# A change to a kernel

A Trainium2 kernel in Tile. Each change is traced through the code before it is run; then its result is given, and at the end why.

## The inputs

From the reference program:

~~~python
D_MODEL = 1024
BATCH = 1
SEQ = 1024
DEPTH = 2
N_MIXERS = 3
EXPAND = 2
D_INNER = EXPAND * D_MODEL
GLA_HEADS = 4
GLA_DK = D_MODEL // GLA_HEADS
GLA_DV = D_INNER // GLA_HEADS
GLA_RANK = 16
GLA_GATE_NORM = 16.0
GLA_CHUNK = 64
DSA_HEADS = 16
DSA_HEAD_DIM = D_INNER // DSA_HEADS
IDX_HEADS = 8
IDX_DIM = 64
TOPK_MAX = 256
Q_BLOCK = 128
ATTN_SCALE = DSA_HEAD_DIM ** -0.5
INDEX_SCALE = (IDX_HEADS ** -0.5) * (IDX_DIM ** -0.5)
CONV_WIDTH = 31
ROPE_THETA = 500000.0
DSA_ROT_DIM = DSA_HEAD_DIM // 4
IDX_ROT_DIM = IDX_DIM // 4
PLE_DIM = 256
ALPHA = (2 * DEPTH) ** 0.25
BETA = (8 * DEPTH) ** -0.25
NORM_EPS = 1e-5
GLA_IN = 2 * GLA_HEADS * GLA_DK + 2 * D_INNER + GLA_RANK
DSA_IN = 2 * D_INNER + 2 * DSA_HEAD_DIM + IDX_HEADS * IDX_DIM + IDX_DIM + IDX_HEADS
CONV_IN = 3 * D_INNER
kernel_name = 'hybrid_gla_dsa_conformer_deepnorm'
_drawn_inputs = setup_inputs
def setup_inputs(seed: int = 0) -> dict:
    key = jax.random.key(seed)
    ks = jax.random.split(key, 24)
    n_gla = len(range(0, DEPTH, N_MIXERS))
    n_dsa = len(range(1, DEPTH, N_MIXERS))
    n_conv = len(range(2, DEPTH, N_MIXERS))
    def normal(k, shape, scale):
        return jax.random.normal(k, shape, jnp.float32) * scale
    x = normal(ks[0], (BATCH, SEQ, D_MODEL), 1.0)
    p = normal(ks[1], (DEPTH, BATCH, SEQ, PLE_DIM), 1.0)
    offsets = jax.random.randint(ks[2], (BATCH, 1), 0, 1024, dtype=jnp.int32)
    positions = offsets + jnp.arange(SEQ, dtype=jnp.int32)[None, :]
    return {
        'x': x,
        'p': p,
        'positions': positions,
        'gla_w_in': normal(ks[3], (n_gla, D_MODEL, GLA_IN), D_MODEL ** -0.5),
        'gla_w_a2': normal(ks[4], (n_gla, GLA_RANK, GLA_HEADS * GLA_DK), GLA_RANK ** -0.5),
        'gla_b_a': normal(ks[5], (n_gla, GLA_HEADS * GLA_DK), 0.1),
        'gla_gn_g': 1.0 + normal(ks[6], (n_gla, D_INNER), 0.02),
        'gla_w_out': normal(ks[7], (n_gla, D_INNER, D_MODEL), BETA * D_INNER ** -0.5),
        'dsa_w_in': normal(ks[8], (n_dsa, D_MODEL, DSA_IN), D_MODEL ** -0.5),
        'dsa_w_out': normal(ks[9], (n_dsa, D_INNER, D_MODEL), BETA * D_INNER ** -0.5),
        'conv_w_in': normal(ks[10], (n_conv, D_MODEL, CONV_IN), D_MODEL ** -0.5),
        'conv_dw_w': normal(ks[11], (n_conv, CONV_WIDTH, D_INNER), CONV_WIDTH ** -0.5),
        'conv_dw_b': normal(ks[12], (n_conv, D_INNER), 0.02),
        'conv_ln_g': 1.0 + normal(ks[13], (n_conv, D_INNER), 0.02),
        'conv_ln_b': normal(ks[14], (n_conv, D_INNER), 0.02),
        'conv_w_out': normal(ks[15], (n_conv, D_INNER, D_MODEL), BETA * D_INNER ** -0.5),
        'ln_g': 1.0 + normal(ks[16], (DEPTH, D_MODEL), 0.02),
        'ln_b': normal(ks[17], (DEPTH, D_MODEL), 0.02),
        'ple_w': normal(ks[18], (DEPTH, PLE_DIM, D_MODEL), 0.5 * PLE_DIM ** -0.5),
        'ple_gate_w': normal(ks[19], (DEPTH, D_MODEL, D_MODEL), D_MODEL ** -0.5),
    }
def setup_inputs(seed=0):
    import zlib
    import numpy as np
    out = dict(_drawn_inputs(seed))
    spreads = {}
    factors = {'gla_w_a2': 2.724, 'gla_b_a': 6.041, 'gla_gn_g': 8.0}
    for name, (base, spread) in spreads.items():
        noise = np.random.default_rng([zlib.crc32(name.encode()), seed]).standard_normal(out[name].shape)
        drawn = base * np.exp(spread * noise) if base else spread * noise
        out[name] = __import__('jax').numpy.asarray(drawn.astype(out[name].dtype))
    for name, factor in factors.items():
        out[name] = (out[name] * factor).astype(out[name].dtype)
    return out
~~~

## The kernel

This version passes the check below. Parts that the changes do not touch are left out, as marked.

~~~python
import heapq
import math
from contextlib import ExitStack
import concourse.bass as bass
import concourse.tile as tile
from concourse import mybir
from concourse._compat import with_exitstack
F32 = mybir.dt.float32
F32R = mybir.dt.float32r
BF16 = mybir.dt.bfloat16
F16 = mybir.dt.float16
I32 = mybir.dt.int32
U8 = mybir.dt.uint8
AF = mybir.ActivationFunctionType
OP = mybir.AluOpType
PSUM = bass.MemoryType.PSUM
D = 1024
L = 1024
NH = 2
HT = 512
NK = 8
GH = 4
ALPHA = 4.0 ** 0.25
EPS = 1e-5
# ... lines 25 to 36 left out
IDX_FREQ = HEAD_FREQ[0::2]
class NotReady(Exception):
    pass
class Flow:
    def __init__(self, nc):
        self.pe = nc.tensor
# ... lines 43 to 49 stand in the diff
        self.pe.transpose(out, in_, ident)
        self.now += 0.109
    def at(self, t, fn):
        heapq.heappush(self.heap, (t, self.n, fn))
        self.n += 1
    def after(self, dt, fn):
        self.at(self.now + dt, fn)
    def chain(self, *steps):
        (_, first), rest = steps[0], steps[1:]
        first()
        if rest:
            self.after(rest[0][0], lambda: self.chain((0, rest[0][1]), *rest[1:]))
    def req(self, *have):
        if not all(have):
            raise NotReady
    def ordered(self, steps):
        count = [0]
        def wrap(i, f):
            def g():
                self.req(count[0] == i)
                f()
                count[0] += 1
            return g
        return [wrap(i, f) for i, f in enumerate(steps)]
    def one(self, late):
        t, _, fn = heapq.heappop(self.heap)
        try:
            fn()
            return True
        except NotReady:
            late.append((max(t, self.now) + 0.3, fn))
            return False
    def put_back(self, late):
        for t, fn in late:
            self.at(t, fn)
    def pace(self):
        late = []
        while self.heap and self.heap[0][0] <= self.now:
# ... lines 88 to 91 left out
    def need(self, have):
        late = []
        while not have():
            if self.one(late):
                self.put_back(late)
                late = []
        self.put_back(late)
    def drain(self):
        late = []
        while self.heap:
            if self.one(late):
                self.put_back(late)
                late = []
        assert not late
    def run(self, *gens):
        for g in gens:
            for _ in g:
                self.pace()
class Weights:
# ... lines 111 to 113 left out
        self.due = 0.0
        self.staged, self.parts = {}, {}
# ... lines 116 to 118 left out
    def step(self):
        if self.ns >= min(self.nu + 2, len(self.seq)):
            return False
        n, i = self.ns, self.part
        if i == 0:
            self.loads(n + 1)
            self.parts[n] = tuple(self.pool.tile([128, 1024], F32R, tag=t, name=t, bufs=4) for t in ("whi", "wlo"))
        st = self.staged[n]
        hi, lo = self.parts[n]
        c = slice((i % 2) * 512, (i % 2) * 512 + 512)
        if i < 2:
            self.nc.scalar.activation(hi[:, c], st[:, c], AF.Copy)
        else:
            self.nc.vector.tensor_sub(lo[:, c], st[:, c], hi[:, c].bitcast(F32))
        self.part = (i + 1) % 4
        if i == 3:
            self.staged.pop(n)
            self.ns += 1
            self.loads(self.ns + 2)
        return True
    def loads(self, upto):
        while self.nd < min(upto, len(self.seq)):
            st = self.pool.tile([128, 1024], F32, tag="wst", name="wst", bufs=2)
            self.nc.sync.dma_start(st, self.seq[self.nd][1])
            self.staged[self.nd] = st
            self.nd += 1
# ... lines 145 to 150 left out
class Background:
    def __init__(self):
        self.gen, self.gap, self.due = None, 0.0, 0.0
    def set(self, gen, gap):
        self.gen, self.gap = gen, gap
# ... lines 156 to 159 left out
    def step(self):
        try:
            next(self.gen)
        except StopIteration:
            self.gen = None
# ... lines 165 to 168 left out
def trunk_kernel(ctx, tc, x_tok, x_T, p_T, pos, freq, g_q, g_k, g_v, g_z, g_a, g_a2, g_ba, g_gn, g_o,
# ... lines 170 to 172 left out
    fl = Flow(nc)
    mm, after, chain = fl.mm, fl.after, fl.chain
    cp = ctx.enter_context(tc.tile_pool(name="cp", bufs=1))
    wp = ctx.enter_context(tc.tile_pool(name="wp", bufs=1))
    xp = ctx.enter_context(tc.tile_pool(name="xp", bufs=1))
    dp = ctx.enter_context(tc.tile_pool(name="dp", bufs=1, space=bass.MemoryType.DRAM))
    ctx.enter_context(tc.manual_schedule())
    def open_pool(stack, name, **kw):
        return stack.enter_context(tc.tile_pool(name=name, bufs=1, reuse_waits="tile", **kw))
# ... lines 182 to 195 left out
    for half in range(NH):
# ... lines 197 to 213 left out
    def last_outs(half):
        return [((6, 7), ch) for ch in range(2)] if half == 0 else [((7,), ch) for ch in range(2)]
    def do_keys(outs):
        return [(("do", j, ch), d_o[j // 2, ch, j % 2]) for js, ch in outs for j in js]
    dq = lambda h: (("dq", h), d_q[h])
    dz = lambda h: (("dz", h), d_z[h])
    for half in range(NH):
# ... lines 221 to 229 left out
    W = Weights(nc, wp, seq)
    bg = Background()
    fl.pacers += [W.pace, bg.pace]
    negs = cp.tile([128, 128], F32, name="negs")
    iota = negs.bitcast(I32)
    pool.iota(iota, pattern=[[1, 128]], base=0, channel_multiplier=-1)
    ident = cp.tile([128, 128], F32, name="ident")
    dve.tensor_scalar(ident, iota, 0.0, None, op0=OP.is_equal)
    cmask = cp.tile([128, 128], U8, name="cmask")
    dve.tensor_scalar(cmask, iota, 0.0, None, op0=OP.is_ge)
# ... lines 240 to 246 stand in the diff
    kflip = cp.tile([128, 8], F32, name="kflip")
    pool.iota(kflip, pattern=[[128, 8]], base=-254, channel_multiplier=1, allow_small_or_imprecise_dtypes=True)
    ba = cp.tile([128, 8], F32, name="ba")
    gn = cp.tile([128, 16], F32, name="gn")
    lngb = cp.tile([128, 2, 2, 8], F32, name="lngb")
    fq = cp.tile([128, 4], F32, name="fq")
# ... lines 253 to 262 left out
    bias_t = {T: cp.tile([128, 128 * T + 128], BF16, name=f"bias{T}") for T in range(4)}
    x2s = dp.tile([NK, 128, L], F32, name="x2s")
    rope_s = dp.tile([4, 128, L], F32, name="rope_s")
    kv_s = dp.tile([6, 128, HT], F32, name="kv_s")
# ... lines 267 to 270 left out
    def lo_part(lo, src, hi):
        dve.tensor_sub(lo, src, hi.bitcast(F32))
    def split(hi, lo, src, done=None):
        def second():
            lo_part(lo, src, hi)
            if done:
                done()
        chain((0, lambda: act.activation(hi, src, AF.Copy)), (0.9, second))
    def x_tile():
        return xp.tile([128, HT], F32R, tag="x", name="x", bufs=18)
    class XT:
        def __init__(self):
            self.t = [None] * NK
        def put(self, k, src, alloc=None):
# ... lines 285 to 292 left out
        st = xp.tile([128, HT], F32, tag="xst", name="xst", bufs=2)
# ... lines 294 to 297 left out
        ps = pbank()
# ... lines 299 to 310 left out
        st = wp.tile([128, NK, 16], F32, tag="wsm", name="wsm")
# ... lines 312 to 320 left out
        ps = pbank()
# ... lines 322 to 388 left out
    def v_phase(u, X):
        h = u["h"]
        banks = [pbank(), pbank()] + [pp.tile([128, 512], F32, tag="U", name="U", bufs=2) for _ in range(2)]
        for c in range(4):
            hi, lo = W.take(("v", h, c))
            for t in range(4):
# ... lines 395 to 403 left out
                if c == 3:
                    vh, vl = t2k("v", F32R), t2k("v", F32R)
# ... lines 406 to 442 left out
    def core_steps(u):
        h, half = u["h"], u["half"]
# ... lines 445 to 447 left out
        u["ss"] = lp.tile([128, 4], F32, tag="ss", name="ss", bufs=2)
        u["rs"] = lp.tile([128, 4], F32, tag="rs", name="rs", bufs=2)
        st = {}
# ... lines 451 to 454 left out
        def make_S(c):
            parts = [[lp.tile([128, 512], F32R, tag=f"S{n}{d}", name="S") for n in "hl"] for d in range(2)]
            def high(d):
                return lambda: act.activation(parts[d][0], R[h][:, d], AF.Copy, scale=Dt[:, d, c:c + 1])
            def low(d):
                def f():
                    dve.scalar_tensor_tensor(parts[d][1], R[h][:, d], Dt[:, d, c:c + 1], parts[d][0].bitcast(F32),
                                             op0=OP.mult, op1=OP.subtract)
                    if d:
                        st["S", c] = parts
                        st["made", c] = True
                return f
            chain((0, high(0)), (0.6, high(1)), (0.5, low(0)), (0.6, low(1)))
        def s1(c):
            def f():
                cs = slice(c * 128, c * 128 + 128)
                if c == 0 and half:
                    make_S(0)
                tr = pp.tile([128, 3, 128], F32, tag="tr", name="tr")
                for d in range(2):
                    mm(tr[:, 0], k[:, d, cs], q[:, d, cs], d == 0, d == 1)
                if makes_state(c):
                    for d in range(2):
                        fl.transpose(tr[:, 1 + d], k[:, d, cs], ident)
                Af = Afs[c % 2]
                Ah = lp.tile([128, 128], F32R, tag="Ah", name="Ah", bufs=2)
                Al = lp.tile([128, 128], F32R, tag="Al", name="Al", bufs=2)
                kh = lp.tile([128, 2, 128], F32R, tag="kh", name="kh")
                kl = lp.tile([128, 2, 128], F32R, tag="kl", name="kl")
                def a():
                    dve.copy_predicated(Af, cmask, tr[:, 0])
                    if makes_state(c):
                        act.activation(kh, tr[:, 1:3], AF.Copy)
                def b():
                    if makes_state(c):
                        lo_part(kl, tr[:, 1:3], kh)
                        st["kt", c] = kh, kl
                    act.activation(Ah, Af, AF.Copy)
                def d_():
                    lo_part(Al, Af, Ah)
                    st["A", c] = Ah, Al
                chain((0, a), (0.6, b), (0.7, d_))
            return f
        def s2(c):
            def f():
                if not makes_state(c):
                    return
                fl.req(("kt", c) in st, v[c] is not None, not has_state(c) or ("made", c) in st)
                kh, kl = st.pop(("kt", c))
                vh, vl = v[c]
                for d in range(2):
                    ps = pp.tile([128, 512], F32, tag="U", name="U", bufs=2)
                    mm(ps, kh[:, d], vh, True, False)
                    mm(ps, kh[:, d], vl, False, False)
                    mm(ps, kl[:, d], vh, False, True)
                    if has_state(c):
                        dve.scalar_tensor_tensor(R[h][:, d], R[h][:, d], Dt[:, d, c:c + 1], ps,
# ... lines 512 to 519 stand in the diff
                cs = slice(c * 128, c * 128 + 128)
                fl.req(("A", c) in st, v[c] is not None, not has_state(c) or ("S", c) in st)
                Ah, Al = st.pop(("A", c))
                vh, vl = v[c]
                ps = pp.tile([128, 512], F32, tag="o", name="o")
                ops = [(Ah, vh), (Al, vh), (Ah, vl)]
                if has_state(c):
                    for d, (sh, sl) in enumerate(st.pop(("S", c))):
                        ops += [(qh[:, d, cs], sh), (ql[:, d, cs], sh), (qh[:, d, cs], sl)]
                for i, (l, r) in enumerate(ops):
                    mm(ps, l, r, i == 0, i == len(ops) - 1)
                ot = lp.tile([128, 512], F32, tag="ot", name="ot", bufs=2)
                dve.tensor_copy(ot, ps)
# ... lines 533 to 543 stand in the diff
                    fl.transpose(ps[:, b], ot[:, b * 128:b * 128 + 128], ident)
# ... lines 545 to 559 stand in the diff
            ps = pbank()
            n = 0
            for b in range(nb):
                uh, ul = U(t, b)
                hi, lo = parts[b // 2]
                ws = slice((b % 2) * 512, (b % 2) * 512 + 512)
                for l, r in ((uh, hi), (uh, lo), (ul, hi)):
                    mm(ps, l, r[:, ws], n == 0, n == 3 * nb - 1)
                    n += 1
                if b < nb - 1:
                    yield
            ys = y[:, t, ch * 512:ch * 512 + 512]
            if rs is not None:
                dve.scalar_tensor_tensor(ys, ps, rs[:, t:t + 1], ys, op0=OP.mult, op1=OP.add)
            else:
                dve.tensor_add(ys, ps, ys)
            if norm is not None:
                norm(t)
            yield
    def out_phase(u, y, norm=None):
        def U(t, b):
            fl.need(lambda: u["u"][t] is not None)
# ... lines 582 to 588 stand in the diff
            st = xp.tile([128, HT], F32, tag="xst", name="xst", bufs=2)
            nc.sync.dma_start(st, p_T[layer, k, :, half * HT:half * HT + HT])
            ph, pl = alloc(), alloc()
            after(3.0, lambda ph=ph, pl=pl, st=st: split(ph, pl, st))
            P.append((ph, pl))
        return P
    def norm_steps(y, np_):
# ... lines 596 to 599 left out
        def norm(t):
            def power():
                pool.tensor_scalar(rstd[:, t:t + 1], mv[:, t, 1:2], EPS, 1.0, op0=OP.add, op1=OP.mult)
                pool.tensor_tensor(rstd[:, t:t + 1], rstd[:, t:t + 1], mhalf[:, :1], op=OP.pow)
# ... lines 604 to 608 left out
            def apply():
                dve.tensor_scalar(y[:, t], y[:, t], mv[:, t, 0:1], rstd[:, t:t + 1],
                                  op0=OP.subtract, op1=OP.mult)
                f_done[t] = True
            chain((0, stats), (2.0, apply))
        return norm, f_done
    def tail(layer, Pt, y, y_done, final, tp, xps, x_alloc, tmp, turned=None):
        ple = [tp.tile([128, 4, HT], F32, tag="z", name="ple", bufs=2) for _ in range(2)]
        X1 = [None] * NK
        X = XT()
        def xpose(k):
            fl.need(lambda: all(y_done))
            ps = xps()
            for t in range(4):
                fl.transpose(ps[:, t * 128:t * 128 + 128], y[:, t, k * 128:k * 128 + 128], ident)
            X1[k] = tp.tile([128, HT], F32, tag="v", name="x1", bufs=8)
# ... lines 625 to 627 left out
        for c in range(2):
            hi, lo = W.take(("p", layer, c))
            for b in range(4):
                ps = pbank()
                n = 0
                for k in range(2):
                    ph, pl = Pt[k]
                    bs = slice(k * 512 + b * 128, k * 512 + b * 128 + 128)
                    for l, r in ((hi, ph), (hi, pl), (lo, ph)):
                        mm(ps, l[:, bs], r, n == 0, n == 5)
# ... lines 638 to 644 stand in the diff
                    yield
                    xpose(2 * b + 1)
                    yield
        if turned is not None:
            turned.append(True)
        for b in range(NK):
            def ev(ps, b=b):
                sg = tmp()
                def gated():
                    dve.tensor_mul(sg, sg, ple[b // 4][:, b % 4])
# ... lines 655 to 657 left out
            yield from fm_block(("t", layer, b), X, ev)
    def rope_tables():
        pi, pf, r, kk = (t.rearrange("p d t -> p (d t)") for t in R)
        s = pi
        nc.sync.dma_start(pi.bitcast(I32), bass.AP(tensor=pos.tensor, offset=pos.offset, ap=[[0, 128], [1, L]]))
        yield
        yield
        dve.tensor_copy(pf, pi.bitcast(I32))
        for i in range(2):
            dve.tensor_scalar(r, pf, fq[:, 2 * i:2 * i + 1], None, op0=OP.mult)
            yield
            dve.tensor_scalar(kk, r, 1.0 / (2.0 * math.pi), MAGIC, op0=OP.mult, op1=OP.add)
            dve.tensor_scalar(kk, kk, -MAGIC, None, op0=OP.add)
            for c in TWO_PI:
                yield
                dve.scalar_tensor_tensor(r, kk, -c, r, op0=OP.mult, op1=OP.add)
            dve.tensor_scalar(r, r, 3.1415925, -3.1415925, op0=OP.min, op1=OP.max)
            yield
            act.activation(s, r, AF.Sin)
            act.activation(kk, r, AF.Sin, scale=0.5)
            act.activation(kk, kk, AF.Square)
            yield
            yield
            dve.tensor_scalar(s, s, fq[:, 2 * i + 1:2 * i + 2], None, op0=OP.mult)
            dve.tensor_scalar(kk, kk, -2.0, 1.0, op0=OP.mult, op1=OP.add)
            yield
            nc.sync.dma_start(rope_s[2 * i + 1], s)
            nc.sync.dma_start(rope_s[2 * i], kk)
            yield
            yield
# ... lines 688 to 700 left out
    def small_head(half, X, f32t, alloc, qalloc, tmp, spsum, kih, kil, res):
        hs = slice(half * HT, half * HT + HT)
# ... lines 703 to 719 left out
        def weights():
            pt = spsum()
# ... lines 722 to 740 left out
    def small_kv(half, X, f32t, alloc, tmp, spsum, kh, kl, vh, vl, res):
        hs = slice(half * HT, half * HT + HT)
        ch, sh = alloc(F32), alloc(F32)
        nc.sync.dma_start(ch[0:32], rope_s[0, 0:32, hs])
        nc.sync.dma_start(sh[0:32], rope_s[1, 0:32, hs])
        kf, vf = f32t(), f32t()
        def ev_k(ps):
            def done():
                res["k"] = True
            act.activation(kf, ps, AF.Copy)
            rope(kf[0:32], ch[0:32], sh[0:32], swap_h, tmp, lambda: split(kh, kl, kf, done))
        yield from fm_block(("dk",), X, ev_k)
        def ev_v(ps):
            def turn():
                pt = spsum()
                for t in range(4):
                    fl.transpose(pt[:, t * 128:t * 128 + 128], vf[:, t * 128:t * 128 + 128], ident)
                def done():
                    res["v"] = True
                split(vh, vl, pt, done)
            chain((0, lambda: act.activation(vf, ps, AF.Copy)), (1.2, turn))
        yield from fm_block(("dv",), X, ev_v)
    def index_steps(T, sc, res, kih, kil, ipsum, rtile):
        n = (T + 1) * 128
        t = T % 4
        def step(i, a):
            def f():
                fl.req(res["q"][i] is not None, "w" in res, "ki" in res)
                e = min(n - a, 512)
                e2 = max(e, 256)
                ps = ipsum()
                q = res["q"][i][:, t * 128:t * 128 + 128]
                mm(ps[:, :e2], q, kih[:, a:a + e2], True, False)
                mm(ps[:, :e2], q, kil[:, a:a + e2], False, True)
                r = rtile()
                w = res["w"][:, t, i:i + 1]
                d = sc[:, a:a + e]
                def add():
                    if i == 0:
                        dve.tensor_scalar(d, r[:, :e], w, None, op0=OP.mult)
                    else:
                        dve.scalar_tensor_tensor(d, r[:, :e], w, d, op0=OP.mult, op1=OP.add)
                    if i == 7 and a + 512 >= n:
                        dve.copy_predicated(sc[:, n - 128:], fmask, negs)
                chain((0, lambda: act.activation(r[:, :e], ps[:, :e], AF.Relu)), (0.8, add))
            return f
        return fl.ordered([step(i, a) for i in range(8) for a in range(0, n, 512)])
    def topk_steps(Ts, scs, sp, junk, tmp, on_act=()):
# ... lines 789 to 825 left out
        for b in range(30, -1, -1):
# ... lines 827 to 833 left out
            for j in on_act if b else ():
                n = scs[j].shape[1]
                act.activation(junk()[:, :n], scs[j], AF.Sign, bias=cand[:, j:j + 1].bitcast(F32),
# ... lines 837 to 847 left out
        for j in range(nt):
            n = scs[j].shape[1]
# ... lines 850 to 853 left out
            dve.tensor_scalar(rem[:, j:j + 1], cnt[:, j:j + 1], -1.0, float(TOPK), op0=OP.mult, op1=OP.add)
            e = tmp()[:, :n]
            c = tmp()[:, :n]
            dve.tensor_scalar(e, scs[j], th, None, op0=OP.is_equal)
            yield
            dve.tensor_tensor_scan(c, e, e, 0.0, op0=OP.add, op1=OP.max)
            yield
            dve.scalar_tensor_tensor(c, c, rem[:, j:j + 1], e, op0=OP.is_le, op1=OP.mult)
            yield
            dve.scalar_tensor_tensor(c, scs[j], th, c, op0=OP.is_gt, op1=OP.add)
            yield
            dve.tensor_scalar(bias_t[Ts[j]], c, -1.0, HIDE, op0=OP.add, op1=OP.mult)
            yield
    def causal_bias(T):
        n = 128 * T
        if n:
            pool.memset(bias_t[T][:, :n], 0.0)
        dve.tensor_scalar(bias_t[T][:, n:n + 128], fmask, -HIDE, None, op0=OP.mult)
    def spread(steps, start, length):
        for i, f in enumerate(steps):
# ... lines 874 to 886 stand in the diff
                    W.loads(W.ns + 2)
                    wah = narrow(g_a, 16, lp.tile([128, 1024], F32R, tag="e2", name="wah"))
                    if half == 0:
                        nc.sync.dma_start(ba, g_ba)
                        nc.sync.dma_start(gn, g_gn)
                        nc.sync.dma_start(lngb, ln_gb)
# ... lines 893 to 913 stand in the diff
            for t in range(4):
                pool.tensor_scalar(y[:, t], y[:, t], ALPHA, 0.0, op0=OP.mult, op1=OP.add)
        if half == 0:
            for T in range(2):
                causal_bias(T)
        for h, u in enumerate(units):
            if h == 0:
                fl.run(v_phase(u, X))
                for _ in feeder:
                    pass
                ps = narrow_mm(X, u.pop("wah"))
                A = t2k("ah", F32R, 4), t2k("ah", F32R, 4)
# ... lines 926 to 932 stand in the diff
                        if i == 3:
                            fl.need(lambda: ready)
                            g_phase(u, A)
                        yield
                fl.run(first_z(), qk_phase(u, X))
                load_y()
                if half == 0:
                    bg.finish()
            else:
                fl.need(lambda: "w2" in u)
                g_phase(u, A)
                fl.run(v_phase(u, X), qk_phase(u, X))
            bulk, n = [], 0
            if h:
                bulk.append(out_phase(units[h - 1], y))
                n += 4
            if h < GH - 1:
                g_load(h + 1)
# ... lines 951 to 963 stand in the diff
            bg.finish()
        def gate_x(k):
            if k < 4:
                return t2k("u", F32R), t2k("u", F32R)
            if k < 6:
                return tuple(lp.tile([128, 512], F32R, tag=f"S{n}{k - 4}", name="S") for n in "hl")
            if k == 6:
                gate_x.q = [lp.tile([128, 2, HT], F32R, tag=t, name=t) for t in ("qh", "ql")]
            return tuple(t[:, k - 6] for t in gate_x.q)
        X = XT()
        def final(b, t, X=X, hs=hs):
            nc.sync.dma_start(x2s[b, :, hs], t)
            X.put(b, t)
        fl.run(tail(0, Pt, y, y_done, final, lp, ups, gate_x,
                    lambda: lp.tile([128, HT], F32, tag="uf", name="sg", bufs=2)))
        if half == 0:
            alloc = lambda dt=F32R: t2k("v", dt)
            zz = [lp.tile([128, 4, HT], F32, tag="z", name="zz", bufs=2) for _ in range(2)]
            zi = iter([zz[i // 4][:, i % 4] for i in range(8)])
            f32t = lambda: next(zi)
            tmp = lambda: lp.tile([128, HT], F32, tag="uf", name="rt", bufs=2)
            res = {}
            kih, kil = alloc(), alloc()
            fl.run(small_head(0, X, f32t, alloc, lambda: t2k("u", F32R), tmp, ups, kih, kil, res))
            kh, kl, vh, vl = alloc(), alloc(), alloc(), alloc()
            scs = [sc0[:, 0:384], sc0[:, 384:896]]
# ... lines 990 to 996 stand in the diff
            bg.set(topk_steps([2, 3], scs, cp, lambda: lp.tile([128, 512], BF16, tag="tkj", name="tkj"),
                              lambda: lp.tile([128, HT], F16, tag="tk", name="tk", bufs=2)), 3.0)
        else:
            fl.drain()
    layer0.close()
    ctx1 = ctx.enter_context(ExitStack())
    l1 = open_pool(ctx1, "l1")
    pp = open_pool(ctx1, "pp1", space=PSUM)
    psum[:] = [pp, 2]
    for T in range(4, 8):
        bias_t[T] = l1.tile([128, 128 * T + 128], BF16, name=f"bias{T}")
    kT = [l1.tile([128, L], F32R, name=f"kT{i}") for i in range(2)]
    vT = [l1.tile([128, 8, 128], F32R, name=f"vT{i}") for i in range(2)]
    tabs = [l1.tile([32, HT], F32, name=f"tab{i}") for i in range(2)]
    scp = ExitStack()
    sp = open_pool(scp, "sc")
    scs = [sp.tile([128, 128 * T + 128], F32, name=f"sc{T}") for T in range(4, 8)]
    def spsum():
        return pp.tile([128, 512], F32, tag="S", name="S", bufs=3)
    def small_tile(tag, dt=F32, bufs=2):
        return l1.tile([128, HT], dt, tag=tag, name=tag, bufs=bufs)
    tmp1 = lambda: small_tile("uf")
    tmp2 = lambda: small_tile("rt")
    def q_phase(st, h, X):
        def ev(ps):
            qf = small_tile("qf")
            fl.need(lambda: h < 3 or st.get(("A", h - 3)) == 3)
# ... lines 1024 to 1026 left out
            act.activation(qf, ps, AF.Copy)
            rope(qf[0:32], tabs[0], tabs[1], swap_h, tmp2, lambda: split(qh, ql, qf, done))
        yield from fm_block(("dq", h), X, ev)
    def dz_phase(st, h, X):
        def ev(ps):
            fl.need(lambda: h < 3 or ("u", h - 3, 1) in st)
# ... lines 1033 to 1038 left out
    def load_x2(X, y, half):
# ... lines 1040 to 1045 left out
        X.y = y()
        st = load(0)
        for k in range(NK):
            nxt = load(k + 1) if k + 1 < NK else None
# ... lines 1050 to 1055 left out
        ps = pbank()
# ... lines 1057 to 1060 left out
    def attend(st, h, half, ap):
        stats = lambda n: ap.tile([128, 1], F32, tag="st" + n, name="st" + n, bufs=8)
        def get(*keys):
            fl.req(*(k in st for k in keys))
            return [st[k] for k in keys]
        def A(t):
            def f():
                T = 4 * half + t
                n = 128 * T + 128
                (qh, ql), = get(("q", h))
                fl.req(h < 2 or st["tr"] >= (h - 1) * len(trs))
                st["A", h] = t
                ts_ = slice(t * 128, t * 128 + 128)
                P = ap.tile([128, n], F32, tag=f"P{t}", name="P", bufs=2)
                mx, sm = stats("m"), stats("s")
                lim = 3.0e38
                for a in range(0, n, 512):
# ... lines 1078 to 1080 left out
                    for i, (l, r) in enumerate(((qh, kT[0]), (qh, kT[1]), (ql, kT[0]))):
                        mm(ps[:, :e2], l[:, ts_], r[:, a:a + e2], i == 0, i == 2)
                    dve.tensor_tensor_reduce(P[:, a:a + e], ps[:, :e], bias_t[T][:, a:a + e], op0=OP.add, op1=OP.min,
                                             scale=-ATTN_SCALE, scalar=lim, accum_out=mx)
                    lim = mx
                def scaled():
                    dve.reciprocal(sm, sm)
                    pool.tensor_scalar(P, P, sm, 0.0, op0=OP.mult, op1=OP.add)
# ... lines 1089 to 1093 left out
        def tr(p, j2):
            def f():
                Ps = get(*(("P", h, 2 * p + a) for a in range(2)))
                fl.req(st["tr"] - st["pv"] < 2 + half, st["tr"] - st["ev"] < 2)
                st["tr"] += 1
                pt = pp.tile([128, 2, 2, 128], F32, tag="pt", name="pt", bufs=2)
# ... lines 1100 to 1109 stand in the diff
                    st["PT", h, p, j2] = ph, pl
                    st["ev"] += 1
                split(ph, pl, pt.rearrange("p j a s -> p j (a s)"), done)
            return f
        def pv(p, j2, last):
            def f():
                (ph, pl), *z = get(("PT", h, p, j2), *([("z", h)] if last else []))
                fl.req(h < 6 - half or st["out"] >= h - (5 - half))
                st["pv"] += 1
                if p == 0 and j2 == 0:
                    st["o", h] = pp.tile([128, HT], F32, tag="o", name="o")
                    st["uhl", h] = tuple(ap.tile([128, HT], F32R, tag="u", name="u", bufs=12 - 2 * half)
                                         for _ in range(2))
                o = st["o", h]
                ps = slice(p * 256, p * 256 + 256)
                for jj in range(2):
                    j = 2 * j2 + jj
                    for i, (l, r) in enumerate(((vT[0], ph), (vT[0], pl), (vT[1], ph))):
                        mm(o[:, ps], l[:, j], r[:, jj], j == 0 and i == 0, last and jj == 1 and i == 2)
                if last:
# ... lines 1130 to 1133 left out
                    dve.scalar_tensor_tensor(uf[:, ps], o[:, ps], 0.5, z[0][:, ps], op0=OP.mult, op1=OP.mult)
                    after(0.6, lambda: split(uh[:, ps], ul[:, ps], uf[:, ps], done))
# ... lines 1136 to 1141 left out
        return [fl.ordered(x) for x in ([A(t) for t in range(4)], trs, pvs)]
    def dsa_out(st, js, ch, y, norm=None):
        parts = [W.take(("do", j, ch)) for j in js]
        def U(t, b):
# ... lines 1146 to 1151 left out
    def gate_tiles(tp):
        for tag, bufs in (("z", 3), ("qf", 2), ("rt", 2)):
            for _ in range(bufs):
                yield small_tile(tag, F32R, bufs)
        for _ in range(2):
            yield x_tile()
        while True:
            yield tp.tile([128, HT], F32R, tag="gx", name="gx", bufs=7)
    ixp = ExitStack()
    ip = open_pool(ixp, "ip")
    alloc = lambda dt=F32R: ip.tile([128, HT], dt, tag="v", name="v", bufs=4)
    f32t = lambda: ip.tile([128, HT], F32, tag="zf", name="zf", bufs=3)
    kI = [ip.tile([128, L], F32R, name=f"kI{i}") for i in range(2)]
    for i in range(2):
        nc.sync.dma_start(kI[i][:, 0:HT].bitcast(F32), kv_s[i])
    nb = slice(HT, L)
    res, st = {}, {}
    fl.run(small_head(1, X, f32t, alloc, lambda: ip.tile([128, HT], F32R, tag="u", name="qi", bufs=8), tmp2,
                      spsum, kI[0][:, nb], kI[1][:, nb], res))
    for i in range(2):
        nc.sync.dma_start(kT[i][:, 0:HT].bitcast(F32), kv_s[2 + i])
        nc.sync.dma_start(vT[i][:, 0:4].rearrange("p t d -> p (t d)").bitcast(F32), kv_s[4 + i])
    rt = lambda: ip.tile([128, HT], F32, tag="rt", name="rt", bufs=3)
    steps = [f for T in range(4, 8) for f in index_steps(T, scs[T - 4], res, kI[0], kI[1], spsum, rt)]
    spread(steps, fl.now + 2.0, 50.0)
    v0, v1 = (vT[i][:, 4:].rearrange("p t d -> p (t d)") for i in range(2))
    fl.run(small_kv(1, X, f32t, alloc, tmp2, spsum, kT[0][:, nb], kT[1][:, nb], v0, v1, res))
    X = XT()
    for _ in load_x2(X, lambda: xp.tile([128, 4, D], F32, tag="y", name="y"), 0):
        fl.now += 0.5
        fl.pace()
    y = X.y
    fl.run(q_phase(st, 0, X), dz_phase(st, 0, X), q_phase(st, 1, X))
    fl.drain()
    ixp.close()
    for half in range(NH):
        hs = slice(half * HT, half * HT + HT)
        atp = ExitStack()
# ... lines 1190 to 1196 stand in the diff
        S = [attend(st, h, half, ap) for h in range(16)]
        core = 11.2 if half else 4.7
        start = fl.now
        spread(S[0][0], start, 3.0)
        start += 1.0
        for h in range(16):
            outs = slot_outs(half, h)
            n = (h + 2 < 16) + (h + 1 < 16) + sum(len(js) for js, _ in outs)
            dur = n * B + core
            A_next = S[h + 1][0] if h + 1 < 16 else []
            _, trs, pvs = S[h]
# ... lines 1208 to 1211 left out
        for h in range(16):
# ... lines 1213 to 1217 left out
            fl.run(*bulk)
            for js, ch in slot_outs(half, h):
                fl.run(dsa_out(st, js, ch, y))
        Pt = load_p(1, half, lambda: small_tile("q", F32R, 6))
        norm, y_done = norm_steps(y, l1)
        for js, ch in last_outs(half):
            fl.run(dsa_out(st, js, ch, y, norm if ch else None))
        fl.drain()
# ... lines 1226 to 1231 left out
        tail_gen = tail(1, Pt, y, y_done, lambda b, t, hs=hs: nc.sync.dma_start(out[b * 128:(b + 1) * 128, hs], t),
                        tp, spsum, lambda k: (next(gx), next(gx)), tmp1, turned)
        if half == 0:
            X = XT()
            feeder = load_x2(X, lambda: xp.tile([128, 4, D], F32, tag="y", name="y"), 1)
            due = [fl.now + 8.0]
            def feed_more(now):
# ... lines 1239 to 1246 left out
        fl.drain()
# ... lines 1248 to 1309 left out
~~~

## The check

Each version is built for the chip and then run in the instruction-level simulator with its race detector on. The run must end, and the outputs must be finite and agree with the reference within bounds. A version can fail by a data race, a semaphore race, a deadlock, NaN or inf, wrong values, a read of memory that it has not written, or a refusal by the build. The simulator fills memory that was never written with NaN and refuses most reads of bytes that still belong to an earlier tile. Tile gives a tile its slot at its first write; tiles of one tag take their slots in the order in which the code first writes them, while other ready work may be reordered; a deadlock over slots is found when the kernel is built. The race detector takes semaphore waits and drains, with what follows from them, as order. Queue order serves between TensorE's matmuls and transposes, except in the row-tile case below; on another engine it does not order a compute instruction's write after an earlier compute instruction's read, whatever the distance. It also counts as data races, when nothing orders them, two engines on one PSUM bank and 32-partition quadrant, reads included; two matmuls from different row tiles of one tiling mode into one bank and quadrant; and two Pool instructions in which different Q7 cores both read or both write the same 16 partitions, the cores being counted from each operand's start partition. A wait on an engine's compute instruction covers its earlier compute instructions. Most reads of SBUF or PSUM bytes last written under another tensor's name are refused, padding included.

## Change 1, to the kernel above

~~~diff
--- before.py
+++ after.py
@@ -43,7 +43,7 @@
         self.now, self.n, self.heap, self.pacers = 0.0, 0, [], []
     def mm(self, out, lhsT, rhs, start, stop):
         n = out.shape[-1] if len(out.shape) == 2 else math.prod(out.shape[1:])
-        slow = lhsT.dtype == F32 or n < 256
+        slow = lhsT.dtype != BF16 and (lhsT.dtype == F32 or n < 256)
         self.pe.matmul(out, lhsT, rhs, start=start, stop=stop)
         self.now += n * (4 if slow else 1) / 2400.0
     def transpose(self, out, in_, ident):
@@ -240,7 +240,7 @@
     fmask = cp.tile([128, 128], U8, name="fmask")
     dve.tensor_scalar(fmask, iota, 0.0, None, op0=OP.is_gt)
     pool.memset(negs, NEG)
-    zeros = cp.tile([128, 128], F32, name="zeros")
+    zeros = cp.tile([128, 128], BF16, name="zeros")
     pool.memset(zeros, 0.0)
     mhalf = cp.tile([128, 4], F32, name="mhalf")
     dve.memset(mhalf, -0.5)
@@ -512,8 +512,6 @@
                                                  op0=OP.mult, op1=OP.add)
                     else:
                         dve.tensor_copy(R[h][:, d], ps)
-                if c < 3:
-                    after(1.6, lambda: make_S(c + 1))
             return f
         def s3(c):
             def f():
@@ -533,11 +531,14 @@
                 junk = lp.tile([128, 512], BF16, tag="junk", name="junk")
                 act.activation(junk, ps, AF.Square, accum_out=u["ss"][:, c:c + 1])
                 st["o", c] = ot
+                u["late"] = c == 3
+                if c < 3:
+                    after(0.3, lambda: make_S(c + 1))
             return f
         def s4(c):
             def f():
                 cs = slice(c * 128, c * 128 + 128)
-                fl.req(("o", c) in st, "z" in u)
+                fl.req(("o", c) in st, "z" in u, h == 0 or u["prev"].get("out", 0) > c)
                 ot = st.pop(("o", c))
                 ps = pp.tile([128, 4, 128], F32, tag="oT", name="oT")
                 for b in range(4):
@@ -545,15 +546,15 @@
                 uf = lp.tile([128, 4, 128], F32, tag="uf", name="uf", bufs=2)
                 uh, ul = t2k("u", F32R), t2k("u", F32R)
                 def done():
+                    rc = slice(c, c + 1)
+                    pool.tensor_scalar(u["rs"][:, rc], u["ss"][:, rc], 1.0 / 512.0, EPS, op0=OP.mult, op1=OP.add)
+                    pool.tensor_tensor(u["rs"][:, rc], u["rs"][:, rc], mhalf[:, rc], op=OP.pow)
                     u["u"][c] = uh, ul
-                    if c == 3:
-                        pool.tensor_scalar(u["rs"], u["ss"], 1.0 / 512.0, EPS, op0=OP.mult, op1=OP.add)
-                        pool.tensor_tensor(u["rs"], u["rs"], mhalf, op=OP.pow)
                 chain((0, lambda: dve.tensor_mul(uf, ps, u["z"][:, :, cs])),
                       (0.8, lambda: split(uh, ul, uf.rearrange("p b t -> p (b t)"), done)))
             return f
-        return fl.ordered([s1(0), s2(0), s1(1), s3(0), s2(1), s1(2), s3(1), s2(2), s1(3), s4(0), s3(2), s4(1), s2(3),
-                s3(3), s4(2), s4(3)])
+        return fl.ordered([s1(0), s2(0), s3(0), s1(1), s4(0), s2(1), s3(1), s1(2), s4(1), s2(2), s3(2), s1(3), s4(2),
+                           s2(3), s3(3), s4(3)])
     def accumulate(parts, U, y, ch, rs=None, norm=None):
         nb = 2 * len(parts)
         for t in range(4):
@@ -582,7 +583,10 @@
             return tuple(p[:, b * 128:b * 128 + 128] for p in u["u"][t])
         for ch in range(2):
             parts = [W.take(("o", u["h"], ch, 0)), W.take(("o", u["h"], ch, 1))]
-            yield from accumulate(parts, U, y, ch, u["rs"], norm if ch else None)
+            for i, _ in enumerate(accumulate(parts, U, y, ch, u["rs"], norm if ch else None)):
+                if ch:
+                    u["out"] = (i + 1) // 4
+                yield
     def load_p(layer, half, alloc):
         P = []
         for k in range(2):
@@ -638,7 +642,7 @@
                         n += 1
                     if k == 0:
                         yield
-                dve.tensor_copy(ple[c][:, b], ps)
+                act.activation(ple[c][:, b], ps, AF.Copy)
                 yield
                 if c == 1:
                     xpose(2 * b)
@@ -874,13 +878,10 @@
             fl.at(start + length * (i + 0.5) / len(steps), f)
     B = 512 * 24 / 2400.0
     ups = lambda: pp.tile([128, 512], F32, tag="U", name="U", bufs=2)
-    X = None
-    for half in range(NH):
-        hs = slice(half * HT, half * HT + HT)
-        W.loads(W.ns + 1)
+    def start_half(half):
         X = XT()
         units = [{"half": half, "h": h, "last": half == NH - 1, "v": [None] * 4, "u": [None] * 4} for h in range(GH)]
-        def feed(X=X, half=half):
+        def feed():
             for k in range(NK):
                 put = load_x(X, k, half)
                 if k == 1:
@@ -893,21 +894,35 @@
                         nc.sync.dma_start(fq, freq)
                 if k == 3:
                     g_load(0)
+                if half:
+                    yield
                 put()
                 yield
             g_split(units[0])
             units[0]["wah"] = wah()
             yield
-        feeder = feed()
-        next(feeder)
-        W.step()
-        next(feeder)
+        return X, units, feed()
+    def feed_by(feeder, start, gap):
+        due = [start]
         def feed_more(now):
-            try:
-                next(feeder)
-            except StopIteration:
-                fl.pacers.remove(feed_more)
+            if now >= due[0]:
+                due[0] = now + gap
+                try:
+                    next(feeder)
+                except StopIteration:
+                    fl.pacers.remove(feed_more)
         fl.pacers.append(feed_more)
+    for half in range(NH):
+        hs = slice(half * HT, half * HT + HT)
+        W.loads(W.ns + 1)
+        if half == 0:
+            X, units, feeder = start_half(0)
+            next(feeder)
+            W.step()
+            next(feeder)
+            feed_by(feeder, 0.0, 0.0)
+        else:
+            X, units, feeder = nxt
         y = xp.tile([128, 4, D], F32, tag="y", name="y")
         def load_y(y=y, half=half):
             nc.sync.dma_start(y, x_tok[half * HT:(half + 1) * HT, :].rearrange("(t p) d -> p t d", p=128))
@@ -926,7 +941,7 @@
                 ready = []
                 split(A[0], A[1], ps, lambda: ready.append(1))
                 if half == 0:
-                    bg.set(rope_tables(), 1.2)
+                    bg.set(rope_tables(), 1.7)
                 def first_z():
                     zp = z_phase(u, X)
                     for i, _ in enumerate(zp):
@@ -951,13 +966,14 @@
                 after(8.0, lambda u=units[h + 1]: g_split(u))
                 bulk.append(z_phase(units[h + 1], X))
                 n += 4
+            u["prev"] = units[h - 1]
             steps = core_steps(u)
             spread(steps, fl.now, n * B + 15.5)
             fl.run(*bulk)
             if h == GH - 1:
                 Pt = load_p(0, half, lambda: t2k("ah", F32R, 4))
             else:
-                fl.drain()
+                fl.need(lambda: u.get("late"))
         norm, y_done = norm_steps(y, lp)
         fl.run(out_phase(units[-1], y, norm))
         if half:
@@ -990,7 +1006,15 @@
             rt = lambda: lp.tile([128, HT], F32, tag="ot", name="rl", bufs=2)
             steps = [f for T in (2, 3) for f in index_steps(T, scs[T - 2], res, kih, kil, ups, rt)]
             spread(steps, fl.now + 1.5, 2 * B + 4.5)
-            fl.run(small_kv(0, X, f32t, alloc, tmp, ups, kh, kl, vh, vl, res))
+            nxt = start_half(1)
+            for _ in range(2):
+                next(nxt[2])
+            def kv():
+                for i, _ in enumerate(small_kv(0, X, f32t, alloc, tmp, ups, kh, kl, vh, vl, res)):
+                    if i == 8:
+                        feed_by(nxt[2], fl.now + 0.7, 0.8)
+                    yield
+            fl.run(kv())
             fl.drain()
             for i, t in enumerate((kih, kil, kh, kl, vh, vl)):
                 nc.sync.dma_start(kv_s[i], t.bitcast(F32))
@@ -1100,10 +1124,10 @@
                 for jj in range(2):
                     j = 2 * j2 + jj
                     for a in range(2):
-                        src = zeros
                         if j <= 4 * half + 2 * p + a:
-                            src = Ps[a][:, j * 128:j * 128 + 128]
-                        fl.transpose(pt[:, jj, a], src, ident)
+                            fl.transpose(pt[:, jj, a], Ps[a][:, j * 128:j * 128 + 128], ident)
+                        else:
+                            mm(pt[:, jj, a], zeros, zeros, True, True)
                 ph = ap.tile([128, 2, 256], F32R, tag="ph", name="ph", bufs=2 + half)
                 pl = ap.tile([128, 2, 256], F32R, tag="pl", name="pl", bufs=2 + half)
                 def done():
@@ -1190,7 +1214,7 @@
         ap = open_pool(atp, "at")
         if half == 0:
             tk = lambda: sp.tile([128, L], F16, tag="tk", name="tk", bufs=2)
-            bg.set(topk_steps([4, 5, 6, 7], scs, l1, tk, tk, on_act=(1, 2, 3)), 1.7)
+            bg.set(topk_steps([4, 5, 6, 7], scs, l1, tk, tk, on_act=(1, 2, 3)), 1.8)
         else:
             fl.run(q_phase(st, 0, X), dz_phase(st, 0, X), q_phase(st, 1, X))
         st["tr"] = st["ev"] = st["pv"] = st["out"] = 0
~~~

### Trace

1. The hunks in order.
   - `Flow.mm`: the cost of BF16 operands.
   - `zeros`: F32 becomes BF16 [128,128].
   - `s2`: loses `after(1.6, make_S(c + 1))`. `s3` gains it at 0.3, plus `u["late"]`. Tags S{h,l}{0,1}, one slot each.
   - `s4`: waits on `u["prev"]["out"] > c` and writes `rs` by column. The step list is reordered.
   - `out_phase`: counts `u["out"]`.
   - Tail: the `ple` copy moves to ScalarE.
   - Feeder: split into `start_half` and `feed_by`. The feeder of half 1 starts just before `small_kv` of half 0 and goes on during it (tags x, xst, e2, wsm among them).
   - The rope gap becomes 1.7, and `fl.drain()` becomes `fl.need(late)`.
   - `tr` uses a zero matmul instead of a transpose of zeros. The top-k gap becomes 1.8.

2. Zero matmul. `mm(pt[:, jj, a], zeros, zeros, True, True)` has bf16 stationary and moving [128,128] operands and an fp32 output of 128 columns; `pt` is 2*2*128*4 = 2048 bytes, one bank. Does its `start=True` harm the neighbouring blocks in that bank? The Trainium skill says `first_mm` clears bits over the bank, not data. Each of the four blocks is written once and nothing accumulates, so no value is lost. `pool.memset(zeros, 0.0)` writes the operand. The printed lines show no other reader of `zeros`; left-out lines could hold one.

3. `make_S` moved. Order: s1(0), s2(0), s3(0), s1(1), s4(0), s2(1), s3(1). s3(0) queues make_S(1) after s2(0) has written R, so S(1) reads the state after chunk 0. s2(1) requires `("made", 1)` before changing R, and s3(1) requires `("S", 1)`. The last trip, s3(2), queues make_S(3) after s2(2); s3(3) queues none. In half 1, s1(0) makes S(0). Each S tag has one slot, and S(c+1) is now first written after the matmuls of s3(c) have been emitted, so its wait points backwards.

4. One-slot tiles under the new order. `kh`, `kl`: s2(c) precedes s1(c+1). `o`: the copy and the square are emitted inside s3(c). `ot`, two slots: s3(c) writes and s4(c) reads before s3(c+1). Across heads, ot(3) of h and ot(0) of h+1 may both live; ot(1) of h+1 comes only after s4(0) of h+1, which needs `out` of head h above 0. `out_phase` runs channel half 0 over all four t first, so `u["u"][3]` of head h is already set. Two slots suffice.

5. Does `out` count right? `accumulate` has nb = 4 and yields three times inside the b loop and once after the evacuation. For ch = 1, i = 0,1,2 gives 0; i = 3 gives 1; i = 15 gives 4. So `out > c` means every matmul of t = c has been emitted, and that is the second and last read of `u["u"][c]`. s4(c) of the next head then takes its `u` pair; the former readers are already in the TensorE queue. The hidden default of `t2k` matters little, given eight or more slots.

6. Can the new requirement starve? At h, `out_phase(h-1)` waits with `fl.need` for u[t] of h-1. Its s4(3) needs `out` of h-2 above 3. That phase completed in the `fl.run(*bulk)` of h-1, leaving 4. h = 0 skips the test, so `units[-1]` is harmless. s4(0) of h stalls s2(1) of h until out_phase reaches ch 1, t 0, but out_phase does not depend on the core of h. `need(late)` runs after the bulk, with `out` at 4, and heap entries can progress.

7. What did the removed drain protect? After s3(3), chunk 3's s4 and its split remain.
   - q, k, v, Dt and S are read by s1 to s3, all emitted by then, so `g_phase`, `v_phase` and `qk_phase` of the next head follow their readers.
   - `z` has two slots: z(h+1) is written by the z_phase behind out_phase(h-1) in the bulk, which needed u[3] of h-1, hence after the last `tensor_mul` on z(h-1).
   - `g_split` may be pending, and `fl.need(lambda: "w2" in u)` catches it.
   - `uf`, two slots: a third use would need s4(2) before the split of s4(0). Between them stand two `make_S` chains of 1.7 each, so the 0.8 entry pops first.

8. `rs` by column. `done` writes column c by two Pool instructions and only then sets `u["u"][c]`; `accumulate` reads `rs[:, t:t + 1]` after its `need`. `ss` column c was written by s3(c). Each column is written before it is read, under the same tile. The two Pool instructions start at partition 0, so each core keeps its own 16. `mhalf[:, rc]` is [128,1] of a filled [128,4].

9. The ScalarE copy into `ple` reads PSUM and writes fp32 SBUF, which that engine may do.

10. Early feeder, x slots: 18. The half 0 input takes 0..15; the layer output then takes 16, 17, 0..13, if `put` defaults to `x_tile` (left out). Two `next` calls run load_x(0) and put(0), taking 14 and 15, whose projections are all past. The feed then starts at i == 8. If `fm_block` yields eight times (left out), that is just after dv's first k. Does put(1) write slots 16, 17 ahead of their readers? The first step is due 0.7 later and puts nothing; the put is 0.8 after that. By 1.5 us, dv has emitted about two further k blocks at 0.64 us each. put(2) comes 1.6 later. The x writes trail the reads, so their waits point backwards.

11. Does half 1 read X too early? dv allows about four feeder steps, so k = 0..2 are in before half 1. `v_phase` spends 4*2*3*0.213 = 5.1 us per c, two k each. Even at one step per 1.28 us, two further k arrive per c: 3 and 4 during c = 0, 5 and 6 during c = 1. Supply stays ahead, and `for _ in feeder` finishes the rest. Whether v_phase also waits for X is left out.

12. Names: `start_half` returns its own X, units and generator, so `feed`, `g_split(units[0])` and `wah` refer to half 1. `xst` has two slots with load and put alternating. `e2` and `wsm` were last read by earlier phases of half 0 on printed lines; `small_head`'s use is partly left out.

13. Weighing: no fault follows from the printed lines. The riskiest access is the early put into the x ring during dv, closed by `feed_by(nxt[2], fl.now + 0.7, 0.8)` trailing the matmuls. Second is the dropped drain, closed by `"late"` at s3(3) and `out > c`. What remains is hidden `fm_block`, `t2k` and other uses of `zeros`. The forecast is a pass.

Verdict before the run: it passes the check (chance of passing: 82 in 100).

### Result

The version passed the check.

## Why change 1 passed

A near version read memory that it had not written, or went out of bounds:

~~~text
RuntimeError: Attempt to read data for sbuf tensor rs_3098 (id: 450) accessed memory that's potentially conflicting with
  - rs_1424 (line 449, id: 222)
~~~

From that version to this one:

~~~diff
--- before.py
+++ after.py
@@ -44,5 +44,5 @@
     def mm(self, out, lhsT, rhs, start, stop):
         n = out.shape[-1] if len(out.shape) == 2 else math.prod(out.shape[1:])
-        slow = lhsT.dtype == F32 or n < 256
+        slow = lhsT.dtype != BF16 and (lhsT.dtype == F32 or n < 256)
         self.pe.matmul(out, lhsT, rhs, start=start, stop=stop)
         self.now += n * (4 if slow else 1) / 2400.0
@@ -241,5 +241,5 @@
     dve.tensor_scalar(fmask, iota, 0.0, None, op0=OP.is_gt)
     pool.memset(negs, NEG)
-    zeros = cp.tile([128, 128], F32, name="zeros")
+    zeros = cp.tile([128, 128], BF16, name="zeros")
     pool.memset(zeros, 0.0)
     mhalf = cp.tile([128, 4], F32, name="mhalf")
@@ -547,8 +547,8 @@
                 uh, ul = t2k("u", F32R), t2k("u", F32R)
                 def done():
+                    rc = slice(c, c + 1)
+                    pool.tensor_scalar(u["rs"][:, rc], u["ss"][:, rc], 1.0 / 512.0, EPS, op0=OP.mult, op1=OP.add)
+                    pool.tensor_tensor(u["rs"][:, rc], u["rs"][:, rc], mhalf[:, rc], op=OP.pow)
                     u["u"][c] = uh, ul
-                    if c == 3:
-                        pool.tensor_scalar(u["rs"], u["ss"], 1.0 / 512.0, EPS, op0=OP.mult, op1=OP.add)
-                        pool.tensor_tensor(u["rs"], u["rs"], mhalf, op=OP.pow)
                 chain((0, lambda: dve.tensor_mul(uf, ps, u["z"][:, :, cs])),
                       (0.8, lambda: split(uh, ul, uf.rearrange("p b t -> p (b t)"), done)))
@@ -643,5 +643,5 @@
                     if k == 0:
                         yield
-                dve.tensor_copy(ple[c][:, b], ps)
+                act.activation(ple[c][:, b], ps, AF.Copy)
                 yield
                 if c == 1:
@@ -1125,8 +1125,8 @@
                     j = 2 * j2 + jj
                     for a in range(2):
-                        src = zeros
                         if j <= 4 * half + 2 * p + a:
-                            src = Ps[a][:, j * 128:j * 128 + 128]
-                        fl.transpose(pt[:, jj, a], src, ident)
+                            fl.transpose(pt[:, jj, a], Ps[a][:, j * 128:j * 128 + 128], ident)
+                        else:
+                            mm(pt[:, jj, a], zeros, zeros, True, True)
                 ph = ap.tile([128, 2, 256], F32R, tag="ph", name="ph", bufs=2 + half)
                 pl = ap.tile([128, 2, 256], F32R, tag="pl", name="pl", bufs=2 + half)
~~~

The weak place is `rs`, which `accumulate` reads as `rs[:, t:t + 1]`. The `need` in the `U` of `out_phase` waits only for `u["u"][t]`. The near version wrote all of `rs` at `if c == 3`, so t = 0 could be read before any write. The simulator refused a read of rs_3098 over bytes of rs_1424, an earlier tile (the tag has `bufs=2`).

Here `done` writes column `rc` from `u["ss"][:, rc]` and only then sets `u["u"][c] = uh, ul`. The wait for `u["u"][t]` therefore covers that column. The rule comes from the check's text: most reads of bytes still belonging to an earlier tile are refused.

The message does not name the head; likely it is the last. There `s4` waits for `u["prev"].get("out", 0) > c`, so the core lags behind the bulk. `fl.run(out_phase(units[-1], y, norm))` then follows with no drain.

The kernel before the change also wrote `rs` only at c == 3. Likely its timing protected it. `s4` had no such wait, and `spread` over `n * B + 15.5` put s4(3) near the end of the bulk; `fl.drain()` covered the other heads. Four more edits separate the two versions; none of them touches `rs`.

On a chip. No chip run of this version is shown, and a pass in the simulator leaves that open.

The trace in hindsight. The forecast was right. Step 8 decided it: column c of `rs` is written before `u["u"][c]` is set. The last step nevertheless ranked the x ring and the dropped drain as riskiest, not `rs`.

Step 7 is false in "Between them stand two `make_S` chains of 1.7 each". Only make_S(2), queued by s3(1), must lie between s4(0) and s4(2). make_S(1) is queued by s3(0), before s4(0), and make_S(3) need not have run. The one chain, nominally 0.3 + 1.7 = 2.0, still exceeds 0.8. The step also left out that `split` reads `uf` a second time 0.9 later, at a nominal 1.7, which 2.0 still exceeds.

Step 10's "about two further k blocks" leaves out the index steps that `spread` puts over the same stretch. Their matmuls advance the same clock, so fewer dv blocks may pass in 1.5 us.

Steps 5, 10, 11 and 12 rested partly on left-out lines: `t2k`, `put`, `fm_block`, the reads of X in `v_phase`, and the other users of `e2` and `wsm`. The pass settles these doubts, and that about other readers of `zeros`, for this run in the simulator.

To carry over. When a change delays steps or drops a drain, check that each flag a reader waits on is set after every tile that reader uses, here `u["u"][t]` and `rs` column t, rather than relying on the pacing to have written it.
